# A change to a kernel

A Trainium2 kernel in raw Bass. Each change is traced through the code before it is run; then its result is given, and at the end why.

## The inputs

From the reference program:

~~~python
D_MODEL = 1024
BATCH = 1
SEQ = 128
DEPTH = 2
DEC_BATCH = 1
DEC_SEQ = 256
PAST_LEN = 128
GRID_W = 64
N_MIXERS = 2
N_DIFF = (DEPTH + 1) // 2
N_MLA = DEPTH // 2
N_MOD = 9
D_FF = 2816
DIFF_HEADS = 8
DIFF_HD = 64
DIFF_VD = 2 * DIFF_HD
MLA_HEADS = 16
MLA_NOPE = 64
MLA_ROPE = 32
MLA_QK = MLA_NOPE + MLA_ROPE
MLA_VD = 64
Q_RANK = 768
KV_RANK = 256
ROPE_THETA = 10000.0
EPS = 1e-6
Q_BLOCK = 128
DIFF_SCALE = DIFF_HD ** -0.5
MLA_SCALE = MLA_QK ** -0.5
kernel_name = "diffmla_macaron_adaln_prefix_step"
~~~

## The kernel

This version passes the check below. Parts that the changes do not touch are left out, as marked.

~~~python
import math
from contextlib import ExitStack
import concourse.bass as bass
from concourse import mybir
import numpy as np
F32 = mybir.dt.float32
F32R = mybir.dt.float32r
ALU = mybir.AluOpType
ACT = mybir.ActivationFunctionType
AX = mybir.AxisListType
D = 1024
FF = 2816
P = 128
KD = D // P
KF = FF // P
T = 384
# ... lines 17 to 20 left out
NB = T // P
EPS = 1e-6
DEPTH = 2
DIFF_HEADS, DIFF_HD, DIFF_VD = 8, 64, 128
MLA_HEADS, NOPE, ROPE, MLA_VD = 16, 64, 32, 64
QK = NOPE + ROPE
Q_RANK, KV_RANK = 768, 256
# ... lines 28 to 30 left out
ROW = 512
# ... lines 32 to 35 left out
PHASE = {}
_n = 0
for _name, _i, _count, _width in _ORDER:
    PHASE[_name, _i] = (_n, _count, _width)
    _n += _count
PANELS = _n
SLOTS = 3
MODS = DEPTH * 9 * KD
FIRST_MODS = 2 * KD
WM_SLOTS = 5
# ... lines 46 to 59 left out
PANEL = [(name, i, width) for name, i, count, width in _ORDER for _ in range(count)]
# ... lines 61 to 67 left out
def build_step(nc, d, o):
    ctx = ExitStack()
    with ctx:
        def sem(name):
            return ctx.enter_context(nc.semaphore(name))
        def sb(name, shape, dt=F32, where=ctx):
            return where.enter_context(nc.sbuf_tensor(name, shape, dt))
# ... lines 75 to 77 left out
        h_hi, h_lo = hx_hi[:, :, 0:T], hx_lo[:, :, 0:T]
        w_hi = sb("w_hi", [P, SLOTS, 16 * P], F32R)
        with ExitStack() as part:
            w_raw = sb("w_raw", [P, SLOTS, 16 * P], where=part)
        w_lo = sb("w_lo", [P, SLOTS, 16 * P], F32R)
# ... lines 83 to 86 left out
        sqacc = sb("sqacc", [P, T])
        square = sb("square", [P, T])
        wshift = sb("wshift", [P, 2, 4])
        var = sb("var", [P, NB])
        rstd = sb("rstd", [P, NB])
        std = sb("std", [P, NB])
# ... lines 93 to 95 left out
        gmul = sb("gmul", [P, KD, 2])
        gres = sb("gres", [P, KD, 2])
        ones = sb("ones", [P, P])
        ident = sb("ident", [P, P])
        epsc = sb("epsc", [P, 1])
        nhalf = sb("nhalf", [P, 8])
# ... lines 102 to 195 left out
        ps = ctx.enter_context(nc.psum_tensor("ps", [P, 8, ROW], F32))
# ... lines 197 to 204 left out
        w_loaded = [sem(f"w_loaded{i}") for i in range(SLOTS)]
        w_hi_done = sem("w_hi_done")
        w_lo_done = sem("w_lo_done")
        panel_used = sem("panel_used")
# ... lines 209 to 220 left out
        dve_consts = sem("dve_consts")
        cond_ready = sem("cond_ready")
        out_ready = sem("out_ready")
        x_squared = sem("x_squared")
        x_done = sem("x_done")
        sq_added = sem("sq_added")
        mod_step = sem("mod_step")
        ss_ready = sem("ss_ready")
        var_ready = sem("var_ready")
# ... lines 230 to 235 stand in the diff
        blk_lo = sem("blk_lo")
        bc_ready = sem("bc_ready")
        h_tmp = sem("h_tmp")
        h_lat = sem("h_lat")
# ... lines 240 to 323 left out
        norms = [("in", 0), ("qkv", 0), ("in", 1), ("in", 2), ("down", 0), ("in", 3)]
        ffns = [("in", i) for i in range(4)]
        residuals = [("out", 0), ("wo", 0), ("out", 1), ("out", 2), ("wo", 1), ("out", 3)]
# ... lines 327 to 332 stand in the diff
                on_act = n in DEFER and k % 2 == 0
                CTX_COUNT[n, k] = (on_act, 1 + sum(1 for a, _ in CTX_COUNT.values() if a == on_act))
        def context_done(n, k):
# ... lines 336 to 343 left out
        def xg_val(n, k):
            return KD * DEFER[n] + k + 1
        def temp(n, k):
            return hn[:, k % 3, :] if n in DEFER else hf[:, k % 4, :]
# ... lines 348 to 351 left out
        def mdst(t):
            if t < 12:
                return mqT[:, 4 * (t // 3):4 * (t // 3) + 4, (t % 3) * P:(t % 3 + 1) * P]
            g, slot = divmod(t - 12, 4)
            return mkT[0:QK, 4 * g:4 * g + 4, slot * P:(slot + 1) * P]
        def ddst(t):
            if t < 6:
                return dqT[:, 4 * (t // 3):4 * (t // 3) + 4, (t % 3) * P:(t % 3 + 1) * P]
            g, slot = divmod(t - 6, 4)
            return dkT[:, 4 * g:4 * g + 4, slot * P:(slot + 1) * P]
# ... lines 362 to 366 left out
        def exps_upto(u, per):
            return per * (3 * (u // 2) + (2 if u % 2 == 0 else 3))
        def mla_head(u):
            return 2 * (u // 4) + u % 2
        def mla_pieces(u):
            return PIECES[(u // 2) % 2]
        def mla_exps(u):
# ... lines 374 to 381 stand in the diff
            return lat_val(n, k)
        def wm_loads(q):
            return 16 * (q // WM_SLOTS + 1)
        block = ctx.enter_context(nc.Block())
        @block.sync
        def _(sp):
            def load(n, name, i, at):
                slot, width = n % SLOTS, PHASE[name, i][2]
                if n >= SLOTS:
                    sp.wait_ge(panel_used, n - SLOTS + 1)
                sp.dma_start(w_raw[:, slot, 0:width], src_of(name, i)[at]).then_inc(w_loaded[slot], 16)
# ... lines 393 to 408 left out
            sp.wait_ge(ss_ready, 1)
            asked = FIRST_MODS
            for name, i, count, width in _ORDER:
# ... lines 412 to 414 left out
                for m in range(count):
# ... lines 416 to 418 left out
                    while asked < MODS and (MOD_AT[asked] <= n + 3 or asked < FIRST_MODS + WM_SLOTS) and (
                            asked < FIRST_MODS + WM_SLOTS or MOD_AT[asked - WM_SLOTS] <= n - SLOTS - 1) and (
                            MOD_AT[asked] < PHASE["in", 1][0] or n >= PHASE["in", 1][0]):
# ... lines 422 to 429 left out
        def _(pool):
            nc.gpsimd.memset(condT, 0.0).then_inc(condT_zero, 1)
            nc.gpsimd.memset(ident[:], 0.0).then_inc(pool_consts, 1)
            nc.gpsimd.memset(ones[:], 1.0).then_inc(pool_consts, 1)
# ... lines 434 to 444 stand in the diff
                                        ALU.pow).then_inc(orin_ready, 1)
                pool.wait_ge(orin_ready, h + 1)
                if h >= 2:
                    pool.wait_ge(oT_ready, h - 1)
# ... lines 449 to 456 stand in the diff
            for j in range(KD):
                pool.wait_ge(cT_hi, j + 1)
# ... lines 459 to 465 stand in the diff
                name, i, width = PANEL[n]
                slot = n % SLOTS
                act.wait_ge(w_loaded[slot], 16 * (n // SLOTS + 1))
                if n >= SLOTS:
                    act.wait_ge(panel_used, n - SLOTS + 1)
# ... lines 471 to 476 stand in the diff
                    act.wait_ge(gains, 2 * k + 2)
                nc.scalar.activation(temp(n, k)[:, LAT], temp(n, k)[:, LAT], ACT.Identity, bias=shift,
                                     scale=gm).then_inc(h_lat, 1)
            def contexts(n, k, gm, shift):
                act.wait_ge(h_tmp, lat_val(n, k))
                nc.scalar.activation(temp(n, k)[:, CTX], temp(n, k)[:, CTX], ACT.Identity, bias=shift,
                                     scale=gm).then_inc(h_ctx_act, 1)
            def h_high(n, k):
                act.wait_ge(h_lat, lat_val(n, k))
                act.wait_ge(*context_done(n, k))
                nc.scalar.activation(h_hi[:, k, :], temp(n, k), ACT.Copy).then_inc(h_hi_done, 1)
# ... lines 488 to 496 stand in the diff
                    act.wait_ge(blk_tmp, NB * i + b + 1)
                    nc.scalar.activation(h_hi[:, 0, blk], temp(n, 0)[:, blk], ACT.Identity,
                                         bias=modc[:, shift, c:c + 1], scale=gmul[:, 0, c:c + 1]).then_inc(blk_hi, 1)
# ... lines 500 to 508 stand in the diff
                act.wait_ge(condT_zero, 1)
                nc.scalar.activation(condT[:, :, 0:2], cond_raw, ACT.Silu).then_inc(condT_ready, 1)
                for k in range(KD):
                    if k == 0:
                        act.wait_ge(x_half_in, 16)
                    elif k == KD // 2:
                        act.wait_ge(x_in, 16)
                    nc.scalar.activation(squares_all[:, k, :], x[:, k, :], ACT.Square).then_inc(x_squared, 1)
                def copied(k):
# ... lines 518 to 520 left out
                    nc.scalar.activation(rowm[:, k % 2, :], ps[:, rows_bank(k), 0:2 * P],
                                         ACT.Copy).then_inc(rows_copied, 1)
# ... lines 523 to 527 left out
                act.wait_ge(bc_ready, 1)
                nc.scalar.activation(sqacc[:], ps[:, 6, 0:T], ACT.Copy).then_inc(rb_ready, 1)
# ... lines 530 to 539 left out
            def xg_high(n, k):
                act.wait_ge(shift_ready, 2 * DEFER[n] + 1)
                for s, seg in SEGS:
                    ins = nc.scalar.activation(xg_of(n)[0][:, k, seg], x[:, k, seg], ACT.Copy, scale=gmul[:, k, s:s + 1])
                ins.then_inc(xg_hi_done, 1)
# ... lines 545 to 551 stand in the diff
                    latents(n, k, gmul[:, k, 1:2], modc[:, shift + k, 1:2])
                    if k % 2 == 0:
                        contexts(n, k, gmul[:, k, 0:1], modc[:, shift + k, 0:1])
                    if n == 3:
                        if k < KD - 1:
                            act.wait_ge(xg_used, k + 1)
                        else:
                            act.wait_ge(panel_used, base + 2)
# ... lines 560 to 562 left out
                for m in range(2):
                    act.wait_ge(scaled_out, 2 * DEFER[n] + m + 1)
                    for s, seg in SEGS:
                        ins = nc.scalar.activation(sg[:, m, seg], sg[:, m, seg], ACT.Silu, bias=wshift[:, m, s:s + 1])
                    ins.then_inc(silu_done, 1)
                for m in range(2):
                    act.wait_ge(prod_ready, KF * f + m + 1)
                    nc.scalar.activation(g_hi[:, m, :], prod[:, m, :], ACT.Copy).then_inc(g_hi_done, 1)
            def squares(rb, k):
                act.wait_ge(x_done, rb + k + 1)
                if k > 1:
                    act.wait_ge(sq_added, adds(rb // KD + 1, k - 1))
                nc.scalar.activation(square[:] if k else sqacc[:], x[:, k, :], ACT.Square).then_inc(x_squared, 1)
            def ffn_in(f, start=0):
                base = PHASE["in", f][0]
                for m in range(start, KF):
                    if m > 0:
                        high(base + m + 2)
                    act.wait_ge(panel_used, base + m + 1)
                    nc.scalar.activation(sg[:, m % 2, :], ps[:, bank_pair(m), 0:T], ACT.Silu).then_inc(silu_done, 1)
                    act.wait_ge(prod_ready, KF * f + m + 1)
# ... lines 584 to 603 stand in the diff
                    for k in (2 * j, 2 * j + 1):
                        squares(RES_BASE["wo", l], k)
                        xg_high(late, k)
                        if k == 6:
                            high(base + j + 2)
            def diff():
                U = 2 * DIFF_HEADS
                def exps(u):
                    act.wait_ge(nm_ready, u + 1)
                    for j, (qb, at, slots) in enumerate(pieces(u)):
                        cols = slice(at, at + len(slots) * P)
                        for c in range(2):
                            n = 2 * j + c
                            nc.scalar.activation(e[:, u % 3, c, cols], ps[:, 2 * (u % 3) + c, cols], ACT.Exp,
                                                 bias=nm[:, u % 3, n:n + 1],
                                                 accum_out=drs[:, (u // 2) % 4, c, qb:qb + 1]).then_inc(exp_done, 1)
                act.wait_ge(dve_consts, 1)
                for c in range(6):
# ... lines 622 to 632 left out
                    act.wait_ge(panel_used, base + 2 * c + 2)
                    if c < 4:
# ... lines 635 to 638 left out
                        nc.scalar.activation(rms[:, 0:24], ssq[:, 0:24], ACT.Sqrt, bias=epsc[:, 0:1],
                                             scale=1.0 / DIFF_HD).then_inc(rms_done, 1)
                    else:
                        for blk in range(NB):
                            nc.scalar.activation(v_all[:, 1 + blk, (c - 4) * ROW:(c - 3) * ROW], ps[:, b0 + blk, :],
                                                 ACT.Copy).then_inc(v_done, 1)
# ... lines 645 to 677 left out
            def mla():
# ... lines 679 to 691 left out
                for j in range(KD):
                    act.wait_ge(cT_f, j + 1)
                    src = hf[:, j % 4, :] if j < 6 else ckvf[:, j - 6, :]
# ... lines 695 to 722 left out
                def key_roots(half):
                    act.wait_ge(mred_done, 5 + half)
                    nc.scalar.activation(rms[:, 0:32], ssq[:, 0:32], ACT.Sqrt, bias=epsc[:, 0:1],
                                         scale=1.0 / QK).then_inc(mrms_done, 1)
# ... lines 727 to 738 left out
                def exps(u):
# ... lines 740 to 742 left out
                    for j, (qb, at, slots) in enumerate(mla_pieces(u)):
                        cols = slice(at, at + len(slots) * P)
                        nc.scalar.activation(me[:, u % 4, cols], ps[:, u % 4, cols], ACT.Exp,
                                             bias=nm[:, u % 4, j:j + 1],
# ... lines 747 to 767 left out
            nc.scalar.activation(cond[:], cond[:], ACT.Silu).then_inc(cond_ready, 1)
# ... lines 769 to 774 left out
            act.wait_ge(panel_used, PHASE["qkv", 0][0])
# ... lines 776 to 787 left out
            act.wait_ge(panel_used, PHASE["down", 0][0])
# ... lines 789 to 797 left out
        def _(v):
            nc.vector.memset(hn[:, 0, :], 0.0).then_inc(zeros_ready, 1)
            nc.vector.memset(epsc[:], EPS).then_inc(dve_consts, 1)
            nc.vector.memset(nhalf[:], -0.5).then_inc(dve_consts, 1)
            def low(n):
                width = PANEL[n][2]
                slot = n % SLOTS
                v.wait_ge(w_hi_done, n + 1)
                nc.vector.tensor_tensor(w_lo[:, slot, 0:width], w_raw[:, slot, 0:width],
# ... lines 807 to 812 stand in the diff
                if before + s > 0:
                    v.wait_ge(mod_step, 2 * before + s - 1)
                nc.vector.scalar_tensor_tensor(mod_prod[:] if s == 0 else panel, panel, 1.0, cond[:, s, :],
                                               ALU.mult, ALU.mult,
                                               accum_out=modc[:, q, s:s + 1]).then_inc(mod_step, 1)
            mods = iter(range(2 * (MODS - FIRST_MODS)))
            def mod_units_now(n):
                for _ in range(n):
                    j, s = divmod(next(mods), 2)
                    slot = j % WM_SLOTS
                    mod_half(FIRST_MODS + j, s, wm[:, slot, :], (wm_loaded[slot], wm_loads(j)), j)
            gain_count = [0]
            def gain(ins):
                gain_count[0] += 1
                ins.then_inc(gains, 1)
                v.wait_ge(gains, gain_count[0])
            def one_plus_scale(layer, part, ks):
                scale = 72 * layer + 24 * part + 8
                gain(nc.vector.scalar_tensor_tensor(gmul[:, ks], modc[:, scale + ks.start:scale + ks.stop, :], 1.0,
                                                    norm_g[:, 3 * layer + part, ks], ALU.add, ALU.mult))
            def norm_gains(layer, part):
# ... lines 834 to 837 left out
                one_plus_scale(layer, part, slice(0, KD))
# ... lines 839 to 841 left out
                gain(nc.vector.tensor_tensor(modc[:, gate:gate + 8, :], modc[:, gate:gate + 8, :],
                                             bmod[:, gate:gate + 8, :], ALU.add))
                gain(nc.vector.tensor_scalar(gres[:], modc[:, gate:gate + 8, :], factor, None, ALU.mult))
# ... lines 845 to 850 stand in the diff
                        v.wait_ge(rb_ready, ROOT_COPY[n])
                    elif n and k >= 3:
                        v.wait_ge(h_lo_done, h_val(n, k - 3))
                    nc.vector.tensor_tensor(temp(n, k), x[:, k, :], sqacc[:], ALU.mult).then_inc(h_tmp, 1)
                    return
                nc.vector.tensor_tensor(temp(n, k), x[:, k, :], ps[:, 6, 0:T], ALU.mult).then_inc(h_tmp, 1)
            def context(n, k, shift):
                v.wait_ge(h_tmp, lat_val(n, k))
                nc.vector.tensor_scalar(temp(n, k)[:, CTX], temp(n, k)[:, CTX], gmul[:, k, 0:1],
                                        modc[:, shift + k, 0:1], ALU.mult, ALU.add).then_inc(h_ctx, 1)
            def h_low(n, k):
                v.wait_ge(h_hi_done, lat_val(n, k))
                nc.vector.tensor_tensor(h_lo[:, k, :], temp(n, k), h_hi[:, k, :].bitcast(F32),
                                        ALU.subtract).then_inc(h_lo_done, 1)
            def first_norm():
# ... lines 866 to 868 left out
                for k in range(1, KD):
                    v.wait_ge(x_squared, k + 1)
                    if k > 1:
                        v.wait_ge(sq_added, k - 1)
                    nc.vector.tensor_tensor(sqacc[:], squares_all[:, 0, :] if k == 1 else sqacc[:],
                                            squares_all[:, k, :], ALU.add).then_inc(sq_added, 1)
# ... lines 875 to 901 left out
                    context(0, k, 0)
                    h_low(0, k)
                low(2)
# ... lines 905 to 934 stand in the diff
                shift = 72 * layer + 24 * part
                hi, lo = xg_of(n)
                nc.vector.tensor_copy(hi[:, :, T:T + 2], modc[:, shift:shift + KD, :]).then_inc(shift_ready, 1)
                v.wait_ge(shift_ready, 2 * DEFER[n] + 1)
                nc.vector.tensor_tensor(lo[:, :, T:T + 2], modc[:, shift:shift + KD, :],
                                        hi[:, :, T:T + 2].bitcast(F32), ALU.subtract).then_inc(shift_ready, 1)
            def xg_low(n, k):
                hi, lo = xg_of(n)
                v.wait_ge(xg_hi_done, xg_val(n, k))
                for s, seg in SEGS:
                    ins = nc.vector.scalar_tensor_tensor(lo[:, k, seg], x[:, k, seg], gmul[:, k, s:s + 1],
                                                         hi[:, k, seg].bitcast(F32), ALU.mult, ALU.subtract)
                ins.then_inc(xg_lo_done, 1)
            def scale_out(f, n, m):
                bank = bank_pair(m)
                v.wait_ge(panel_used, PHASE["in", f][0] + m + 1)
# ... lines 951 to 953 left out
                nc.vector.tensor_tensor(prod[:, m, :], ps[:, bank + 1, 0:T], sqacc[:], ALU.mult).then_inc(scaled_out, 1)
            def late_norm(f, n, layer, part):
# ... lines 956 to 970 left out
                for m in range(2):
                    v.wait_ge(silu_done, KF * f + m + 1)
                    for s, seg in SEGS:
                        ins = nc.vector.scalar_tensor_tensor(prod[:, m, seg], prod[:, m, seg],
# ... lines 975 to 986 left out
            def update(k, bank):
                for s, seg in SEGS:
                    ins = nc.vector.scalar_tensor_tensor(x[:, k, seg], ps[:, bank, seg], gres[:, k, s:s + 1],
                                                         x[:, k, seg], ALU.mult, ALU.add)
                ins.then_inc(x_done, 1)
            def ffn_in(f, start=0):
                base = PHASE["in", f][0]
                for m in range(start, KF):
# ... lines 995 to 998 left out
                    v.wait_ge(panel_used, base + m + 1)
# ... lines 1000 to 1006 left out
                    nc.vector.tensor_tensor(g_lo[:, m, :], prod[:, m % 2, :], g_hi[:, m, :].bitcast(F32),
                                            ALU.subtract).then_inc(g_ready, 1)
            def ffn_out(f, layer, part, after, late=None):
                base, rb = PHASE["out", f][0], RES_BASE["out", f]
                for j in range(2 * KD):
                    k = j // 2
                    mod_units_now(mod_units("out", f, j))
                    if j == 0:
                        residual_gains(layer, part, 0.5)
                        if after:
                            norm_gains(*after)
                        if late:
                            shift_columns(late, *after)
                    if j % 2 == 0 and after:
                        if k > 1:
                            add_square(rb, k - 1)
                        if late and k:
                            xg_low(late, k - 1)
                    if j % 2:
                        v.wait_ge(panel_used, base + j + 1)
                        update(k, 6 + k % 2)
                    if base + j + 2 < PANELS and j < 2 * KD - 1:
# ... lines 1029 to 1036 stand in the diff
                norm_gains(*after)
                shift_columns(late, *after)
                for j in range(4):
                    for b in range(2):
# ... lines 1041 to 1043 left out
                        if k:
                            xg_low(late, k - 1)
                        if j % 2 and b == 0:
                            v.wait_ge(out_ready, 2 * l + j // 2 + 1)
                        else:
                            v.wait_ge(panel_used, base + j + 1)
                        update(k, (2 if j % 2 else 4) + b)
# ... lines 1051 to 1057 stand in the diff
                count[0] += 1
                ins.then_inc(dve, 1)
                v.wait_ge(dve, count[0])
            def rope(X, groups, half, off, blk):
                r = 4 * half
                cos = ropes[:, 0, blk, off:off + r].unsqueeze(1).to_broadcast([P, groups, r])
                sin = ropes[:, 1, blk, off:off + r].rearrange("p (c h f) -> p c h f", c=2, h=2)
# ... lines 1065 to 1069 left out
                for h in range(2):
                    sh = sin[:, :, h, :].unsqueeze(1).to_broadcast([P, groups, 2, half])
                    ins = nc.vector.tensor_tensor(B4[:, :, :, h, :], X4[:, :, :, 1 - h, :], sh, ALU.mult)
                step(ins)
                step(nc.vector.tensor_tensor(X, a1, b1, ALU.add))
            def diff():
                step(nc.vector.tensor_scalar(gq[:, 0, :], gq[:, 0, :], DIFF_SCALE, None, ALU.mult))
                step(nc.vector.tensor_scalar(subg[:], subg[:], 1.0 - LAM_INIT, None, ALU.mult))
                for c in range(4):
# ... lines 1079 to 1097 left out
                    for b in range(NB):
                        t8 = to[:, b, :].rearrange("p (g e) -> p g e", g=8)
                        g8 = gq[:, is_k, :].unsqueeze(1).to_broadcast([P, 8, DIFF_HD])
                        ins = nc.vector.tensor_tensor(t8, t8, g8, ALU.mult)
# ... lines 1102 to 1115 left out
                def top(u):
                    v.wait_ge(s_ready, u + 1)
                    for j, (qb, at, slots) in enumerate(pieces(u)):
                        ins = nc.vector.tensor_reduce(nm[:, u % 3, 2 * j:2 * j + 2],
# ... lines 1120 to 1122 left out
                def mix(u):
# ... lines 1124 to 1130 left out
                    for j, (qb, at, slots) in enumerate(pieces(u)):
                        cols = slice(at, at + len(slots) * P)
                        ins = nc.vector.scalar_tensor_tensor(a[:, u % 2, cols], e[:, u % 3, 1, cols],
# ... lines 1134 to 1179 left out
            def mla():
# ... lines 1181 to 1249 left out
                for half in range(2):
# ... lines 1251 to 1261 left out
                    for b in range(4):
                        ins = nc.vector.tensor_tensor(mkn[:, half, b, :, 0:NOPE],
# ... lines 1264 to 1271 left out
                    for b in range(4):
                        ins = nc.vector.tensor_tensor(mkn[:, half, b, :, 0:NOPE], mkn[:, half, b, :, 0:NOPE],
# ... lines 1274 to 1280 left out
                def top(u):
                    v.wait_ge(ms_ready, u + 1)
                    for j, (qb, at, slots) in enumerate(mla_pieces(u)):
                        ins = nc.vector.tensor_reduce(nm[:, u % 4, j:j + 1], ps[:, u % 4, at:at + len(slots) * P],
# ... lines 1285 to 1292 left out
                def scale(u):
# ... lines 1294 to 1298 left out
                    for j, (qb, at, slots) in enumerate(mla_pieces(u)):
                        cols = slice(at, at + len(slots) * P)
                        ins = nc.vector.tensor_scalar(ma[:, u % 2, cols], me[:, u % 4, cols],
                                                      ri[:, u % 4, j:j + 1], None, ALU.mult)
                    ins.then_inc(ma_done, 1)
                for u in range(U + 6):
# ... lines 1305 to 1308 left out
                    if u >= 9 and u % 4 == 1:
# ... lines 1310 to 1312 left out
                        nc.vector.tensor_copy(h_hi[:, pr, :], ps[:, bank, 0:T]).then_inc(mo_hi, 1)
                        v.wait_ge(mo_hi, pr + 1)
                        nc.vector.tensor_tensor(h_lo[:, pr, :], ps[:, bank, 0:T],
                                                h_hi[:, pr, :].bitcast(F32), ALU.subtract).then_inc(mo_lo, 1)
# ... lines 1317 to 1327 left out
            nc.vector.tensor_tensor(kpw_lo[:], kpw[:], kpw_hi[:].bitcast(F32), ALU.subtract).then_inc(kpw_done, 1)
# ... lines 1329 to 1338 left out
            norm(4, 1, 1)
# ... lines 1340 to 1345 left out
        def _(pe):
            def mm3(out, l_hi, l_lo, r_hi, r_lo, first, last):
                nc.tensor.matmul(out, l_hi, r_hi, start=first, stop=False)
# ... lines 1349 to 1384 stand in the diff
                base = PHASE["in", f][0]
                def part(m, k):
                    for half in range(2):
                        mm = mm3(ps[:, bank_pair(m) + half, 0:T], *w_tile((base + m) % SLOTS, KD * half + k),
                                 h_hi[:, k, :], h_lo[:, k, :], k == 0, k == KD - 1)
                    return mm
                def early(m, k):
                    hi, lo = xg_of(n)
                    for half in range(2):
                        mm = mm3(ps[:, bank_pair(m) + half, 0:T + 2], *w_tile((base + m) % SLOTS, KD * half + k),
                                 hi[:, k, 0:T + 2], lo[:, k, 0:T + 2], k == 0, k == KD - 1)
                    return mm
                if n in DEFER:
                    pe.wait_ge(w_lo_done, base + 1)
                    for k in range(KD):
                        pe.wait_ge(xg_lo_done, xg_val(n, k))
# ... lines 1401 to 1407 stand in the diff
                    for k in range(KD):
                        mm = early(1, k)
                        if k < KD - 1 and n == 3:
                            mm.then_inc(xg_used, 1)
                    mm.then_inc(panel_used, 1)
                else:
# ... lines 1414 to 1433 left out
                    def tiles(m, k):
                        pe.wait_ge(h_lo_done, h_val(n, k))
                        if k == 0:
                            pe.wait_ge(w_lo_done, base + m + 1)
                        mm = part(m, k)
                        if k == KD - 1:
                            mm.then_inc(panel_used, 1)
# ... lines 1441 to 1480 left out
            def ffn_out(f):
# ... lines 1482 to 1484 left out
                for dc in range(KD):
                    if dc >= 2:
                        pe.wait_ge(x_done, rb + dc - 1)
                    for half in range(2):
                        n = base + 2 * dc + half
                        pe.wait_ge(w_lo_done, n + 1)
# ... lines 1491 to 1495 left out
                        mm.then_inc(panel_used, 1)
            def wo(layer, parts, before=None):
                base = PHASE["wo", layer][0]
                rb = RES_BASE["wo", layer]
                for j in range(4):
                    n = base + j
                    pe.wait_ge(w_lo_done, n + 1)
                    if j >= 2:
                        pe.wait_ge(x_done, rb + 2 * (j - 2) + 2)
                    if j % 2 == 0:
                        for k in range(KD):
# ... lines 1507 to 1510 left out
                            for b in range(2):
                                mm = mm3(ps[:, 4 + b, 0:T], *w_tile(n % SLOTS, KD * b + k), h_hi[:, k, :],
                                         h_lo[:, k, :], k == 0, k == KD - 1)
                        mm.then_inc(panel_used, 1)
                    else:
                        for b in range(2):
                            for k in range(KD):
                                mm = mm3(ps[:, 2 + b, 0:T], *w_tile(n % SLOTS, KD * b + k), h_hi[:, k, :],
                                         h_lo[:, k, :], k == 0, k == KD - 1)
                            mm.then_inc(out_ready if b == 0 else panel_used, 1)
            def project(n, kh, per, width, hk, banks, first, last, waits=None, fresh=None):
                for kk in range(per):
                    k = hk + kh * per + kk
                    if waits is not None:
                        pe.wait_ge(waits[0], waits[1] + kh * per + kk)
# ... lines 1526 to 1536 stand in the diff
                def half(c, kh):
                    n = base + 2 * c + kh
                    pe.wait_ge(w_lo_done, n + 1)
                    project(n, kh, 4, ROW, 0, 3 * (c % 2), kh == 0, kh == 1,
                            fresh=1 if c == 0 else None).then_inc(panel_used, 1)
# ... lines 1542 to 1548 left out
                for t in range(14):
# ... lines 1550 to 1554 left out
                    for i in range(4):
                        if t < 6:
                            src = qn[:, t % 3, (4 * (t // 3) + i) * P:(4 * (t // 3) + i + 1) * P]
                        else:
                            g, slot = divmod(t - 6, 4)
                            src = kn[:, slot, (4 * g + i) * P:(4 * g + i + 1) * P]
# ... lines 1561 to 1793 left out
        half = r // 4
# ... lines 1795 to 1857 left out
~~~

## The check

Each version is built for the chip and then run in the instruction-level simulator with its race detector on. The run must end, and the outputs must be finite and agree with the reference within bounds. A version can fail by a data race, a semaphore race, a deadlock, NaN or inf, wrong values, a read of memory that it has not written, or a refusal by the build. The simulator fills memory that was never written with NaN and refuses most reads of bytes that still belong to an earlier tile.

## Change 1, to the kernel above

~~~diff
--- before.py
+++ after.py
@@ -230,6 +230,8 @@
         rstd_ready = sem("rstd_ready")
         std_ready = sem("std_ready")
         root_ready = sem("root_ready")
+        bc_first = sem("bc_first")
+        half_hi = sem("half_hi")
         blk_tmp = sem("blk_tmp")
         blk_full = sem("blk_full")
         blk_hi = sem("blk_hi")
@@ -327,6 +329,7 @@
         DEFER = {2: 0, 3: 1, 5: 2}
         ROOT_COPY = {0: 1, 2: 2, 3: 3, 5: 4}
         PLAIN = {1: 0, 4: 1}
+        HALF = 1024
         CTX_COUNT = {}
         for n in range(6):
             for k in range(1 if n in PLAIN else 0, KD):
@@ -374,8 +377,6 @@
             return 6 * (u // 4) + (2, 4, 5, 6)[u % 4]
         def lat_val(n, k):
             return KD * n + k + 1 - sum(1 for p in PLAIN if p <= n)
-        def roots(n):
-            return n + 1 - sum(1 for p in PLAIN if p <= n)
         def adds(n, k):
             return KD - 1 + (KD - 2) * (n - 1) + k
         def h_val(n, k):
@@ -434,11 +435,9 @@
             pool.wait_ge(pool_consts, 2)
             nc.gpsimd.affine_select(out=ident[:], in_=ident[:], compare_op=ALU.not_equal, fill=1.0, base=0,
                                     pattern=[[-1, P]], channel_multiplier=1).then_inc(pool_consts, 1)
-            def norm(n):
-                pool.wait_ge(var_ready, roots(n))
-                nc.gpsimd.tensor_tensor(rstd[:], var[:], nhalf[:, 0:NB], ALU.pow).then_inc(rstd_ready, 1)
             pool.wait_ge(dve_consts, 2)
-            norm(0)
+            pool.wait_ge(var_ready, 1)
+            nc.gpsimd.tensor_tensor(rstd[:], var[:], nhalf[:, 0:NB], ALU.pow).then_inc(rstd_ready, 1)
             for h in range(DIFF_HEADS):
                 pool.wait_ge(ovar_ready, h + 1)
                 nc.gpsimd.tensor_tensor(orin[:, h % 2, :], ovar[:, h % 2, :], nhalf[:, 0:NB],
@@ -449,8 +448,6 @@
                 nc.gpsimd.tensor_tensor(onrm[:, h % 2], oraw[:, h % 2],
                                         orin[:, h % 2, :].unsqueeze(2).to_broadcast([P, NB, DIFF_VD]),
                                         ALU.mult).then_inc(on_done, 1)
-            norm(2)
-            norm(3)
             pool.wait_ge(dvar_ready, 1)
             nc.gpsimd.tensor_tensor(drin[:].rearrange("p a b -> p (a b)"), dvar[:].rearrange("p a b -> p (a b)"),
                                     nhalf[:, 0:2 * NB], ALU.pow).then_inc(drin_ready, 1)
@@ -459,7 +456,6 @@
                 src = hf[:, j % 4, :] if j < 6 else ckvf[:, j - 6, :]
                 nc.gpsimd.tensor_tensor(h_lo[:, j, :], src, h_hi[:, j, :].bitcast(F32),
                                         ALU.subtract).then_inc(cT_lo, 1)
-            norm(5)
         @block.scalar
         def _(act):
             def high(n):
@@ -471,6 +467,18 @@
                 nc.scalar.activation(w_hi[:, slot, 0:width], w_raw[:, slot, 0:width], ACT.Copy).then_inc(w_hi_done, 1)
             def high_of(name, i, k):
                 high(PHASE[name, i][0] + k)
+            def high_half(n, i, half):
+                slot = n % SLOTS
+                act.wait_ge(w_loaded[slot], 16 * (n // SLOTS + 1))
+                act.wait_ge(panel_used, n - SLOTS + 1)
+                cols = slice(HALF * half, HALF * half + HALF)
+                nc.scalar.activation(w_hi[:, slot, cols], w_raw[:, slot, cols], ACT.Copy).then_inc(
+                    w_hi_done if half else half_hi, 1)
+            def root(n):
+                act.wait_ge(ss_ready, n + 1)
+                ss = ps[:, 4:4 + NB, T] if n in PLAIN else ps[:, 6, T:T + NB]
+                nc.scalar.activation(std[:], ss, ACT.Sqrt, bias=epsc[:, 0:1],
+                                     scale=1.0 / D).then_inc(std_ready, 1)
             def latents(n, k, gm, shift):
                 act.wait_ge(h_tmp, lat_val(n, k))
                 if n == 0:
@@ -488,9 +496,7 @@
             def norm(n, layer, part):
                 shift = 72 * layer + 24 * part
                 i = PLAIN[n]
-                act.wait_ge(ss_ready, n + 1)
-                nc.scalar.activation(std[:], ps[:, 6, T:T + NB], ACT.Sqrt, bias=epsc[:, 0:1],
-                                     scale=1.0 / D).then_inc(std_ready, 1)
+                root(n)
                 for b in range(NB):
                     blk = slice(b * P, (b + 1) * P)
                     c = 1 if b < 2 else 0
@@ -500,9 +506,7 @@
                 for k in range(1, KD):
                     latents(n, k, gmul[:, k, 1:2], modc[:, shift + k, 1:2])
                     h_high(n, k)
-                    if k == 1:
-                        high_of(*norms[n], 1)
-                    if k == 4:
+                    if k == 5:
                         high_of(*norms[n], 2)
             def first_norm():
                 act.wait_ge(condT_in, 16)
@@ -545,7 +549,9 @@
             def late_norm(f, n, layer, part):
                 shift = 72 * layer + 24 * part
                 base = PHASE["in", f][0]
+                root(n)
                 high(base + 2)
+                nc.scalar.activation(var[:], var[:], ACT.Silu)
                 act.wait_ge(bc_ready, n + 1)
                 nc.scalar.activation(sqacc[:], ps[:, 6, 0:T], ACT.Copy).then_inc(rb_ready, 1)
                 for k in range(KD):
@@ -584,20 +590,24 @@
                     nc.scalar.activation(g_hi[:, m, :], prod[:, m % 2, :], ACT.Copy).then_inc(g_hi_done, 1)
             def ffn_out(f, late=None):
                 base = PHASE["out", f][0]
-                if f in (0, 2):
-                    act.wait_ge(dve_consts, 1)
-                    nc.scalar.activation(std[:, 0:1], epsc[:, 0:1], ACT.Sqrt)
+                if f < 3:
+                    nc.scalar.activation(var[:], var[:], ACT.Sqrt)
                 for j in range(2 * KD):
                     if base + j + 2 < PANELS and j < 2 * KD - 1:
                         high(base + j + 2)
+                    if j == 2 * KD - 1 and f in (0, 2):
+                        high_half(base + j + 2, f // 2, 0)
                     if j % 2 and f < 3:
                         squares(RES_BASE["out", f], j // 2)
                         if late:
                             xg_high(late, j // 2)
                 if f == 1:
                     high(base + 2 * KD + 1)
+                elif f < 3:
+                    high_half(base + 2 * KD + 1, f // 2, 1)
             def wo(l, late):
                 base = PHASE["wo", l][0]
+                nc.scalar.activation(var[:], var[:], ACT.Sqrt)
                 for j in range(4):
                     if 0 < j < 3:
                         high(base + j + 2)
@@ -807,6 +817,17 @@
                                         w_hi[:, slot, 0:width].bitcast(F32), ALU.subtract).then_inc(w_lo_done, 1)
             def low_of(name, i, k):
                 low(PHASE[name, i][0] + k)
+            def low_half(n, i, half):
+                slot = n % SLOTS
+                cols = slice(HALF * half, HALF * half + HALF)
+                if half:
+                    v.wait_ge(w_hi_done, n + 1)
+                else:
+                    v.wait_ge(half_hi, i + 1)
+                ins = nc.vector.tensor_tensor(w_lo[:, slot, cols], w_raw[:, slot, cols],
+                                              w_hi[:, slot, cols].bitcast(F32), ALU.subtract)
+                if half:
+                    ins.then_inc(w_lo_done, 1)
             def mod_half(q, s, panel, loaded, before):
                 if s == 0:
                     v.wait_ge(*loaded)
@@ -845,6 +866,9 @@
             def invert(n):
                 v.wait_ge(ss_ready, n + 1)
                 nc.vector.tensor_scalar(var[:], ps[:, 6, T:T + NB], 1.0 / D, EPS, ALU.mult, ALU.add).then_inc(var_ready, 1)
+            def reciprocal(n):
+                v.wait_ge(std_ready, n)
+                nc.vector.reciprocal(rstd[:], std[:]).then_inc(root_ready, 1)
             def scaled(n, k):
                 if n in ROOT_COPY:
                     if k == 0:
@@ -905,30 +929,43 @@
             def norm(n, layer, part):
                 shift = 72 * layer + 24 * part
                 i = PLAIN[n]
-                blocks = [(b, slice(b * P, (b + 1) * P), 1 if b < 2 else 0) for b in range(NB)]
-                v.wait_ge(std_ready, i + 1)
-                nc.vector.reciprocal(rstd[:], std[:]).then_inc(root_ready, 1)
-                v.wait_ge(bc_ready, n + 1)
-                for b, blk, c in blocks:
-                    nc.vector.tensor_tensor(temp(n, 0)[:, blk], x[:, 0, blk], ps[:, 6, blk],
-                                            ALU.mult).then_inc(blk_tmp, 1)
-                for b, blk, c in blocks:
+                def rows(b):
+                    return slice(b * P, (b + 1) * P)
+                def block_scaled(b):
+                    if b == 0:
+                        v.wait_ge(bc_first, i + 1)
+                    else:
+                        v.wait_ge(bc_ready, n + 1)
+                    src = ps[:, 3, 0:P] if b == 0 else ps[:, 6, rows(b)]
+                    nc.vector.tensor_tensor(temp(n, 0)[:, rows(b)], x[:, 0, rows(b)], src, ALU.mult).then_inc(blk_tmp, 1)
+                def block_full(b):
+                    c = 1 if b < 2 else 0
                     v.wait_ge(blk_tmp, NB * i + b + 1)
-                    nc.vector.tensor_scalar(temp(n, 3)[:, blk], temp(n, 0)[:, blk], gmul[:, 0, c:c + 1],
+                    nc.vector.tensor_scalar(temp(n, 3)[:, rows(b)], temp(n, 0)[:, rows(b)], gmul[:, 0, c:c + 1],
                                             modc[:, shift, c:c + 1], ALU.mult, ALU.add).then_inc(blk_full, 1)
-                for b, blk, c in blocks:
+                def block_low(b):
                     v.wait_ge(blk_full, NB * i + b + 1)
                     v.wait_ge(blk_hi, NB * i + b + 1)
-                    nc.vector.tensor_tensor(h_lo[:, 0, blk], temp(n, 3)[:, blk], h_hi[:, 0, blk].bitcast(F32),
-                                            ALU.subtract).then_inc(blk_lo, 1)
+                    nc.vector.tensor_tensor(h_lo[:, 0, rows(b)], temp(n, 3)[:, rows(b)],
+                                            h_hi[:, 0, rows(b)].bitcast(F32), ALU.subtract).then_inc(blk_lo, 1)
+                reciprocal(n)
+                block_scaled(0)
+                block_full(0)
+                block_scaled(1)
+                block_scaled(2)
+                block_low(0)
+                block_full(1)
+                block_low(1)
+                block_full(2)
+                block_low(2)
                 for k in range(1, KD):
                     scaled(n, k)
                     if k > 1:
                         h_low(n, k - 1)
                     context(n, k, shift)
-                    if k == 2:
-                        low_of(*norms[n], 1)
-                    if k == 5:
+                    if k == 3:
+                        low_half(PHASE[norms[n]][0] + 1, i, 1)
+                    if k == 7:
                         low_of(*norms[n], 2)
                 h_low(n, KD - 1)
             def shift_columns(n, layer, part):
@@ -1029,8 +1066,10 @@
                         low(base + j + 2)
                 if late:
                     xg_low(late, KD - 1)
-                    invert(late)
+                    reciprocal(late)
                     low(base + 2 * KD + 1)
+                elif after:
+                    low_half(base + 2 * KD + 1, f // 2, 0)
             def wo(l, after, late):
                 base, rb = PHASE["wo", l][0], RES_BASE["wo", l]
                 residual_gains(l, 1, 1.0)
@@ -1051,7 +1090,7 @@
                     if 0 < j < 3:
                         low(base + j + 2)
                 xg_low(late, KD - 1)
-                invert(late)
+                reciprocal(late)
                 low(base + 5)
             count = [0]
             def step(ins):
@@ -1349,36 +1388,45 @@
                 nc.tensor.matmul(out, l_hi, r_lo, start=False, stop=False)
                 return nc.tensor.matmul(out, l_lo, r_hi, start=False, stop=last)
             def sum_squares(n):
-                if n:
+                if n == 0:
+                    pe.wait_ge(sq_added, KD - 1)
+                else:
                     pe.wait_ge(sq_added, adds(n, KD - 2))
+                if n in DEFER:
                     pe.wait_ge(x_squared, KD * (n + 1))
-                else:
-                    pe.wait_ge(sq_added, KD - 1)
                 for b in range(NB):
-                    mm = nc.tensor.matmul(ps[:, 6, T + b:T + b + 1], sqacc[:, b * P:(b + 1) * P], ones[:, 0:1],
-                                          start=True, stop=n == 0)
-                    if n:
-                        mm = nc.tensor.matmul(ps[:, 6, T + b:T + b + 1], square[:, b * P:(b + 1) * P], ones[:, 0:1],
+                    col = T + (0 if n in PLAIN else b)
+                    out = ps[:, 4 + b if n in PLAIN else 6, col:col + 1]
+                    mm = nc.tensor.matmul(out, sqacc[:, b * P:(b + 1) * P], ones[:, 0:1], start=True, stop=n == 0)
+                    if n in DEFER:
+                        mm = nc.tensor.matmul(out, square[:, b * P:(b + 1) * P], ones[:, 0:1], start=False, stop=True)
+                if n in PLAIN:
+                    pe.wait_ge(x_squared, KD * (n + 1))
+                    for b in range(NB):
+                        mm = nc.tensor.matmul(ps[:, 4 + b, T:T + 1], square[:, b * P:(b + 1) * P], ones[:, 0:1],
                                               start=False, stop=True)
                 mm.then_inc(ss_ready, 1)
             def broadcast(n):
+                if n == 0:
+                    pe.wait_ge(rstd_ready, 1)
+                else:
+                    pe.wait_ge(root_ready, n)
                 if n in PLAIN:
-                    pe.wait_ge(root_ready, PLAIN[n] + 1)
-                else:
-                    pe.wait_ge(rstd_ready, roots(n))
+                    nc.tensor.matmul(ps[:, 3, 0:P], rstd[:, 0:1].to_broadcast([P, P]), ident[:], start=True,
+                                     stop=True).then_inc(bc_first, 1)
                 for b in range(NB):
                     mm = nc.tensor.matmul(ps[:, 6, b * P:(b + 1) * P], rstd[:, b:b + 1].to_broadcast([P, P]),
                                           ident[:], start=True, stop=True)
                 mm.then_inc(bc_ready, 1)
             def fill(count):
                 for _ in range(count):
-                    nc.tensor.matmul(ps[:, 4, 0:P], ident[:], ones[:], start=True, stop=True)
+                    nc.tensor.matmul(ps[:, 2, 0:P], ident[:], ones[:], start=True, stop=True)
             def norm(n):
-                fill(6)
+                fill(3)
                 sum_squares(n)
                 fill(2)
                 broadcast(n)
-                fill(5)
+                fill(2)
             def w_tile(slot, t, n=P):
                 return w_hi[:, slot, t * n:(t + 1) * n], w_lo[:, slot, t * n:(t + 1) * n]
             def ffn_in(f, n):
@@ -1401,7 +1449,7 @@
                         mm = early(0, k)
                         if k == 2:
                             sum_squares(n)
-                        elif k == 5:
+                        elif k == 3:
                             broadcast(n)
                     mm.then_inc(panel_used, 1)
                     pe.wait_ge(w_lo_done, base + 2)
@@ -1526,11 +1574,18 @@
                     if fresh is not None and k:
                         pe.wait_ge(h_lo_done, h_val(fresh, k))
                     for blk in range(NB):
+                        out, cols = ps[:, banks + blk, 0:width], slice(blk * P, (blk + 1) * P)
                         if fresh is not None and k == 0:
-                            pe.wait_ge(blk_lo, NB * PLAIN[fresh] + blk + 1)
-                        mm = mm3(ps[:, banks + blk, 0:width], h_hi[:, k, blk * P:(blk + 1) * P],
-                                 h_lo[:, k, blk * P:(blk + 1) * P], *w_tile(n % SLOTS, kk, width),
-                                 first and kk == 0, last and kk == per - 1)
+                            at = NB * PLAIN[fresh] + blk + 1
+                            hi, lo = w_tile(n % SLOTS, kk, width)
+                            pe.wait_ge(blk_hi, at)
+                            nc.tensor.matmul(out, h_hi[:, k, cols], hi, start=True, stop=False)
+                            nc.tensor.matmul(out, h_hi[:, k, cols], lo, start=False, stop=False)
+                            pe.wait_ge(blk_lo, at)
+                            mm = nc.tensor.matmul(out, h_lo[:, k, cols], hi, start=False, stop=False)
+                        else:
+                            mm = mm3(out, h_hi[:, k, cols], h_lo[:, k, cols], *w_tile(n % SLOTS, kk, width),
+                                     first and kk == 0, last and kk == per - 1)
                 return mm
             def diff():
                 base = PHASE["qkv", 0][0]
~~~

### Trace

1. The hunks in order.
 - New semaphores `bc_first`, `half_hi`; `HALF = 1024`; `roots` deleted.
 - Pool: the `norm` helper goes. Only the n=0 power remains, on `var_ready` 1. `norm(2)`, `norm(3)`, `norm(5)` go.
 - ACT: `high_half`, `root`. `norm` uses `root` and drops `high_of(...,1)`; panel 2 moves from k=4 to k=5. `late_norm` gets `root(n)` and a Silu on `var`. `ffn_out` and `wo` get a Sqrt on `var`, and `ffn_out` gets half panels.
 - DVE: `low_half`, `reciprocal`, a reordered `norm`, half panels; `invert(late)` becomes `reciprocal(late)`.
 - PE: `sum_squares` for n in PLAIN goes to banks 4..6 column T. `broadcast` adds bank 3. `fill` moves to bank 2 with smaller counts. The deferred broadcast moves to k==3. `project` splits the first tile.

2. Counts of `std_ready` and `root_ready`. `root(n)` runs for n=1..5: n=1 and 4 in `norm`, n=2, 3, 5 in `late_norm`. Each increments `std_ready` by 1, so the n-th root gives n. `reciprocal(n)` waits `std_ready` >= n and increments `root_ready` to n; `broadcast(n)` waits n. The order of n is 1, 2, 3, 4, 5 on all engines, and n=0 uses `rstd_ready` 1. `var_ready` 1 comes from `invert(0)` in `first_norm`, an omitted region whose call site is not printed; the passing code needed it for `roots(0)=1`. The counts agree.

3. Does `std` have a write-after-read hazard? `root(n+1)` waits `ss_ready` n+2, posted by PE after `sum_squares(n+1)`, which follows `broadcast(n)` on PE, which waited `root_ready` n. MATMULs complete in program order, so the read of `std` precedes. `rstd` rewritten by `reciprocal(n+1)` is after `std_ready` n+1, hence after `ss_ready`, hence after `broadcast(n)` has completed. Both close.

4. `var` as ACT scratch. ACT does in-place Sqrt and Silu on `var[:]`, with no semaphore. DVE's `invert(0)` writes `var`, and Pool reads it for `rstd`. The first ACT touch is `ffn_out(0)`, long after `bc_ready` 1, which ACT waited for in n=0 work (`act.wait_ge(bc_ready, 1)`). PE's broadcast(0) waited for `rstd_ready`, so Pool's read is covered. Between successive ACT operations on `var`: `ffn_out(0)` Sqrt in place, then `wo(0)` Sqrt, then `late_norm` Silu. These are same-engine read-after-write accesses with no explicit wait on that write. Does something else cover each? The first Sqrt has no attached increment; but many ACT operations with increments follow, and a wait on a later ACT operation's effect covers completion, ACT being strict FIFO. Between Sqrt in `wo` and Silu in `late_norm` stands `root(n)`, which waits `ss_ready`, derived from `x_squared` of later ACT squares. Before `wo`'s Sqrt, long chains exist likewise. The removed form wrote `std[:, 0:1]` from `epsc`. Values: `var` holds mean+EPS positive; sqrt positive; silu of a positive is positive. Sequence: sqrt, sqrt, silu, and so on: always positive and finite. After this nobody reads `var` as data. Both operands have the same address, elementwise in place, as `cond` already is.

5. ACT `root` in `late_norm`: waits `ss_ready` n+1. For n=2 the PE posts at k==2 inside `early(0,k)`, after `xg_lo_done` for k=0..2 and `w_lo_done` base+1. Then `broadcast` at k==3 waits `root_ready`. DVE `reciprocal(late)` sits in `ffn_out` after `xg_low(late, 7)` and before `low(base + 2*KD + 1)`. Is there a cycle? PE needs `w_lo_done` base_in+1, which is panel base_out+16, lowered by `low(base+j+2)` at j=14, earlier on DVE. `low(base+17)` after it waits for `w_hi_done` from ACT, whose high of base+17 precedes for f=1 (`if f == 1: high(base + 2*KD+1)`), before `late_norm`. For n=2, 5 in `wo`, high(base+5) appears in the j==3 loop at `if k == 6`: also earlier. ACT `high(base_in+2)` comes after `root` and waits for `panel_used` base_in+2-2 = base_in, the release of the previous phase's last panel, already issued on PE. No cycle.

6. ss locations for deferred n: bank 6, columns T..T+NB, stays. `root` for DEFER reads bank 6 on ACT after `ss_ready`; PE at once runs `early(0,3)` into `bank_pair(0)` banks and then `broadcast` in bank 6 waiting on `root_ready`. Is `bank_pair(0)` disjoint from 6? It is left out, but formerly DVE read bank 6 at the same moment, and the sum matmuls between early steps needed the same disjointness. `first_mm` clears of bank 6 touch no open group by then. DVE's `reciprocal` reads SBUF only. Good.

7. Plain n: `sum_squares` writes banks 4, 5, 6 at column 384. Who uses banks 4 and 5? `update(k, 6 + k % 2)` reads 6 and 7 in `ffn_out`; FFN-in uses `bank_pair`. PE `norm(1)` runs after `ffn_out(0)`'s matmuls. Is bank 6 free of DVE's update for k=6? PE waits `sq_added` adds(n, 6), i.e. DVE square additions through k=6, whose `x_squared` follows `x_done` 7. DVE issues add_square(k-1) at j even, so k-1=6 comes at k=7; update k=6 is done since ACT squared x6 after `x_done`. Bank 6 is free; update k=7 reads bank 7. Banks 4 and 5: last FFN-in read by DVE or ACT is older than `out` groups through g_ready. Splitting the starts: three groups, each in its own bank, opened then closed with `square` after `x_squared`. Each bank has one open group, so the zero region is safe, whereas one bank would have lost the partial sums. `stop=n == 0` false, then True. `fill` writes bank 2: idle for n=1. For n=0, banks 2 and 3 on a cold kernel: `rows_bank(k)` is left out, so a conflict with the row copies before the norm cannot be excluded, and `norm(0)` may call `fill` or not.

8. `root` reads `ps[:, 4:4+NB, T]`: shape [P, 3], step 512 elements, into `std` [P, 3]. Shape agrees. T=384 in a ROW of 512. Banks 4..6 are read by ACT while PE `fill(2)` writes bank 2: disjoint. Then `broadcast` waits `root_ready`.

9. Bank 3 and `project`. `half(c, kh)` uses banks `3*(c%2)+blk`: c=0 uses 0, 1, 2; c=1 uses 3, 4, 5. For n=1, `bc_first` writes bank 3; DVE reads it as `block_scaled(0)`. PE meanwhile writes bank 6 and then `fill(2)` to bank 2, then project c=0 banks 0, 1, 2. The c=1 write to bank 3 follows c=0's full use of h_lo, after DVE block 0. DVE reads bank 6 blocks 1, 2 after `bc_ready`, and `scaled(n,k)` later reads `ps[:, 6, 0:T]`, all 3 blocks, still written by `broadcast`. For n=4 `ffn_in`-style or mla `down` projection: its banks are left out; the old bank-6 sharing remains. `down` widths with `fresh` may use banks from 0 or 3. If banks were 3.., the block-0 matmul waits `blk_hi`, which depends on the ACT read of `temp(n,0)` after `blk_tmp`, after the DVE read. Either way ordered.

10. `project` first tile: `blk_hi` counts NB*i+b+1; ACT increments per block, and PE reads `h_hi` after it. `h_lo` is read after `blk_lo`. The old `first and kk==0` is true at k=0; last false as per > 1. `h_hi` overwritten early? ACT's write of `h_hi` block has a wait on `blk_tmp` only; unchanged. DVE's order: `block_low(0)` waits `blk_hi` 1, produced after `blk_tmp` 1. `temp(n,3)` written in `block_full` before later `scaled(n,3)` needs reads done: `scaled` k≥3 waits `h_lo_done` h_val(n,0), as before; now `block_low(2)` is further ordered ahead, and h_low reads on DVE. Does `blk_lo` cover? With PLAIN, `scaled(n,3)` writes temp 3; the readers are `block_low` on the same engine, unchanged from before.

11. Half panels. n = base_out+17 = qkv base+1, width: HALF 1024 each, so 2048 = 16·P; `project` per=4, ROW=512 gives 2048 for qkv. For "down", 3 `per` × width may be smaller, its width being left out. Without the 32 columns of `kpw`, D×(768+256)=1024 columns; panels of 8·width/count. If the width were under 2048, columns beyond it in `w_raw` would be old bytes from previous panels, not NaN, yet `w_raw` was loaded only to width, and `high_half(…,1)` would read them. ACT first half at j=15: waits `w_loaded` and `panel_used` n-2 = base+15, posted by PE at the end of half j=14. Then squares(7), `high_half(…,1)` raises `w_hi_done` to n+1. The preceding highs run to base+16 at j=14. DVE: `low(base+16)` at j=14, then half 0 waits `half_hi` i+1 with i = f//2 = 0, 1; norm's i = PLAIN = 0, 1. Agrees.

12. DVE `w_lo` slot overwrite: `low_half(…,0)` relies on `half_hi`, after ACT's `panel_used` wait, so the slot is free. `low_half(…,1)` at k==3 waits `w_hi_done` n+1; ACT issued it before `norm`. `w_lo_done` increments in panel order: base+16 at j=14, then 17, then panel 2 at k=7. Half 0 has no increment but DVE completes in order before half 1's increment; yet the skill states only strict FIFO and a held DRAIN start, and the race detector's view of same-engine completion matters. Earlier code relies on this form: `update` increments only the last of two. The sp load of `w_raw` for n+3 waits on `panel_used` after PE use, after `w_lo_done`. ok.

13. High of panel 2 at k==5 waits `panel_used` (base+2)-2 = base, the last out panel: done. `low_of` at k=7 waits `w_hi_done`. PE: c=0 needs panels base and base+1, then fresh `h_lo_done` for k to 7. `h_low(7)` follows `low_of(2)` on DVE, which waits ACT at k=5, no PE dependency beyond the past. ACT after h_high(5) goes on. No cycle. Later code handles panel 3 on.

14. `sqacc` and `square` reuse: for plain n, DVE and ACT rewrite `sqacc` only in later phases. In `late_norm`, ACT overwrites `sqacc` after `bc_ready` n+1, after sums. Fine. `f < 3` at f=2 with `x_squared` KD*(n+1) is unchanged.

15. Weighing. No fault is established. The riskiest new accesses are the split sums in banks 4 to 6, closed by the wait on `sq_added` and `x_squared`, and bank 3, closed by `bc_first` and `blk_hi`. Residual risk: the left-out `rows_bank`, `down` width, and whether banks 2 and 4 are in use at norm(4). The forecast is a pass.

Verdict before the run: it passes the check (chance of passing: 74 in 100).

### Result

The version passed the check. It also gave the right result on a Trainium2 chip.

## Why change 1 passed

A near version read memory that it had not written, or went out of bounds:

~~~text
RuntimeError: Attempt to read data for sbuf tensor std (id: 18) accessed memory that's uninitialized
~~~

From that version to this one (the hunks that bear on the fault; 3 others are left out):

~~~diff
--- before.py
+++ after.py
@@ -551,5 +552,5 @@
                 root(n)
                 high(base + 2)
-                nc.scalar.activation(std[:], std[:], ACT.Silu)
+                nc.scalar.activation(var[:], var[:], ACT.Silu)
                 act.wait_ge(bc_ready, n + 1)
                 nc.scalar.activation(sqacc[:], ps[:, 6, 0:T], ACT.Copy).then_inc(rb_ready, 1)
@@ -591,5 +592,5 @@
                 base = PHASE["out", f][0]
                 if f < 3:
-                    nc.scalar.activation(std[:], std[:], ACT.Sqrt)
+                    nc.scalar.activation(var[:], var[:], ACT.Sqrt)
                 for j in range(2 * KD):
                     if base + j + 2 < PANELS and j < 2 * KD - 1:
@@ -607,5 +608,5 @@
             def wo(l, late):
                 base = PHASE["wo", l][0]
-                nc.scalar.activation(std[:], std[:], ACT.Sqrt)
+                nc.scalar.activation(var[:], var[:], ACT.Sqrt)
                 for j in range(4):
                     if 0 < j < 3:
~~~

The easiest place to break was the discarded ScalarE operation that uses a buffer as both input and output. In `ffn_out(0)` it is the first ScalarE use of its buffer, and it reads before it writes. This version uses `nc.scalar.activation(var[:], var[:], ACT.Sqrt)`. `var` already holds `invert(0)`'s output: Pool's first power waits `pool.wait_ge(var_ready, 1)`, PE's `broadcast(0)` waits `rstd_ready` 1, and ScalarE waits `act.wait_ge(bc_ready, 1)` before it gets there. `std` has no such writer, because its first full write is `root(1)`, called from `norm` after `ffn_out(0)`.

The near version ran the same Sqrt on `std[:]`, and the message names `std` as uninitialized. It gives no instruction; `ffn_out(0)` is the likely one, being the first printed read. The rule comes from the message and the stated check: an activation like this one, which reads never-written SBUF, is refused. The old line escaped it by reading `epsc` and writing only `std[:, 0:1]`.

A second risk closes too. The plain sums stay open across a wait, but each has its own bank, `ps[:, 4 + b, T:T + 1]`. The Trainium skill's PSUM page says a start in a shared bank and quadrant clears the other groups' written-bits.

The trace in hindsight. The forecast was right. Step 4 decided it: `invert(0)` fills `var` and the `bc_ready` chain orders it before ScalarE's first use.

Step 10 is false: "`scaled` k≥3 waits `h_lo_done` h_val(n,0)". That wait stands inside `if n in ROOT_COPY`, which excludes 1 and 4; for those, VectorE's queue order puts `block_low` before `scaled(n, 3)`, and between them `context` waits on `h_tmp` from later VectorE work. Step 7 speaks for n=0 of "banks 2 and 3", but the bank 3 matmul is under `if n in PLAIN`. Step 5's "panel base_out+16" fits n=3; for n=2 and 5 panel base_in is `wo`'s base+4.

Steps 2, 6, 7, 9 and 11 rested partly on left-out lines: the `invert(0)` call, `bank_pair`, `rows_bank`, the "down" banks and width. The result shows no failure from them under this check.

To carry over. When a discarded in-place operation is added or moved to another buffer, find the first write of every byte it reads and the waits that put that write before its first execution.
